# A change to a kernel

A Trainium2 kernel in raw Bass. Each change is traced through the code before it is run; then its result is given, and at the end why.

## The inputs

From the reference program:

~~~python
D_MODEL = 1024
BATCH = 1
SEQ = 512
DEPTH = 1
PLE_DIM = 256
EPS = 1e-6
GM_WIDTH = 512
GM_GROUPS = 8
GM_CHUNK = 128
HG_HEADS = 4
HG_KEY = 128
HG_VAL = 128
HG_CHUNK = 64
HG_KW = HG_HEADS * HG_KEY
HG_VW = HG_HEADS * HG_VAL
IN_SPLITS = [GM_WIDTH, GM_WIDTH, HG_KW, HG_KW, HG_VW, HG_VW, D_MODEL, D_MODEL]
IN_COLS = sum(IN_SPLITS)
N_GROUPS = 4
EXP_PER_GROUP = 8
N_EXPERTS = N_GROUPS * EXP_PER_GROUP
TOP_K = 2
D_EXPERT = 512
MOE_BLOCK = 128
CHUNK = 64
Q_BLOCK = 128
SB_HEADS = 8
SB_HEAD_DIM = 64
SB_WIDTH = SB_HEADS * SB_HEAD_DIM
GLA_HEADS = 4
GLA_KEY_WIDTH = D_MODEL // 2
GLA_VALUE_WIDTH = D_MODEL
GLA_DK = GLA_KEY_WIDTH // GLA_HEADS
GLA_DV = GLA_VALUE_WIDTH // GLA_HEADS
GLA_GATE_RANK = 16
GLA_GATE_TAU = 16.0
D_FF = 4 * D_MODEL
SPLIT_SIZES = (SB_WIDTH, SB_WIDTH, SB_WIDTH,
               GLA_KEY_WIDTH, GLA_KEY_WIDTH, GLA_VALUE_WIDTH, GLA_VALUE_WIDTH, GLA_GATE_RANK,
               D_MODEL, D_MODEL)
_drawn_inputs = setup_inputs
def setup_inputs(seed=0):
    out = dict(first_inputs(seed))
    for name, value in second_inputs(seed + 1).items():
        if name != "x":
            out[name + "_2"] = value
    return out
def setup_inputs(seed=0):
    import zlib
    import numpy as np
    out = dict(_drawn_inputs(seed))
    spreads = {}
    factors = {'gm_ln_g': 8.0,
     'gm_ln_b': 27.722,
     'hg_lb_param': 4.399,
     'g_ple': 5.382,
     'norm_mix_2': 3.531,
     'b_gate_up_2': 3.983,
     'gla_norm_2': 21.502,
     'norm_mlp_2': 10.646,
     'norm_final_2': 8.046}
    for name, (base, spread) in spreads.items():
        noise = np.random.default_rng([zlib.crc32(name.encode()), seed]).standard_normal(out[name].shape)
        drawn = base * np.exp(spread * noise) if base else spread * noise
        out[name] = __import__('jax').numpy.asarray(drawn.astype(out[name].dtype))
    for name, factor in factors.items():
        out[name] = (out[name] * factor).astype(out[name].dtype)
    return out
~~~

## The kernel

This version passes the check below. Parts that the changes do not touch are left out, as marked.

~~~python
from contextlib import ExitStack
import concourse.bass as bass
from concourse import mybir
ALU = mybir.AluOpType
ACT = mybir.ActivationFunctionType
F32 = mybir.dt.float32
F32R = mybir.dt.float32r
I32 = mybir.dt.int32
AX = mybir.AxisListType
ds = bass.ds
P = 128
EPS = 1e-6
HUGE = 3.0e38
class Gemm:
    def __init__(self, after, units, chunks, taker, ktiles=4, tiles=4):
        self.taker, self.after = taker, after
# ... lines 17 to 37 left out
def two_blocks(nc, A, out):
    T, D = A["x"].shape[1:]
    NT, KT = T // P, D // P
# ... lines 41 to 45 left out
    HC = 64
# ... lines 47 to 80 left out
    HALVES = 2
    PARTS = 7
    FH = FF // HALVES
    g_ff = []
    last = g_out2
    for _ in range(HALVES):
# ... lines 87 to 91 left out
    with ctx:
# ... lines 93 to 157 left out
        xn_at = {0: F + 8, 1: 41, 2: F + 36, 6: F + 40}
        xn_at = {n: at(f"xn_{n}", page, [P, NT, D]) for n, page in xn_at.items()}
        xn_at.update({n: xn_at[2] for n in (3, 4, 5)})
        gain = at("gain", F + 48, [P, D])
# ... lines 162 to 189 left out
        rs_hi, rs_lo = (at(f"rs_{half}", F + 42 + n, [P, T], F32R) for n, half in enumerate(("hi", "lo")))
# ... lines 191 to 282 left out
        rg_hi, rg_lo = (at(f"rg_{half}", F + 36 + n, [P, T], F32R) for n, half in enumerate(("hi", "lo")))
# ... lines 284 to 304 left out
        w_hi_done, w_lo_done = sem("w_hi_done"), sem("w_lo_done")
# ... lines 306 to 308 left out
        out_act, out_dve = sem("out_act"), sem("out_dve")
        n_sd = sem("n_sd")
        n_xn, n_tp, n_hi, n_lo = sem("n_xn"), sem("n_tp"), sem("n_hi"), sem("n_lo")
        gain_in, gain_2_in, gain_4_in = sem("gain_in"), sem("gain_2_in"), sem("gain_4_in")
# ... lines 313 to 369 left out
        mlp_left = sem("mlp_left")
        last_root, last_left = sem("last_root"), sem("last_left")
# ... lines 372 to 382 left out
        def rows_count(n, t):
            return n * NT + t + 1
# ... lines 385 to 387 left out
        def taken(g):
            return out_act if g.taker == "act" else out_dve
# ... lines 390 to 397 left out
        def loaded(h, buffers, k):
            base, per = {"one": (1, ONE_LOADS), "sum": (1, SUM_LOADS), "added": (KT, ADDS),
# ... lines 400 to 404 left out
        def early(t):
            return slice(0, 512) if t < 2 else slice(512, D)
        def late(t):
            return slice(512, D) if t < 2 else slice(0, 512)
# ... lines 409 to 411 left out
        def added(h, n, j):
            return g_ff[h][1].tile0 + 4 + 2 * n + j + 1
        def step(h, v):
            return split_count(g_ff[h][1].chunk0 + v)
# ... lines 416 to 438 left out
        def _(sp):
            def load_chunk(c, s, w, cols, kc, ktiles=4):
                if isinstance(c, int):
                    if c >= 2:
                        sp.wait_ge(w_lo_done, split_count(c - 2))
                else:
                    sp.wait_ge(w_lo_done, split_count(c - 2))
# ... lines 446 to 460 left out
            def load_gain(n, g):
                if n in (2, 4):
                    dst, done = (gain_2, gain_2_in) if n == 2 else (gain_4, gain_4_in)
                    sp.dma_start(dst[:, :], g.rearrange("(o d) -> o d", o=1).broadcast_to([P, D])).then_inc(done, 16)
# ... lines 465 to 467 left out
                elif n:
                    sp.wait_ge(n_xn, NT * (2 if n == 3 else n))
                sp.dma_start(gain[:, :], g.rearrange("(o d) -> o d", o=1).broadcast_to([P, D]))\
                    .then_inc(gain_in, 16)
# ... lines 472 to 475 left out
            for b, done in ((0, first_rows_in), (1, w_loaded[0])):
                rows = w_in[b * 2 * P:(b + 1) * 2 * P, 512:2 * 512]
                sp.dma_start(w_stage[0][:, 2 * b:2 * b + 2, :], rows.rearrange("(k p) n -> p k n", p=P)).then_inc(done, 16)
# ... lines 479 to 497 left out
            def load_piece(j, e0, dst=None, done=None):
# ... lines 499 to 506 left out
                dst, done = (ring[j], ring_in[j // 2]) if dst is None else (dst, done)
                sp.dma_start(dst[:, :, :].rearrange("p k n -> p (k n)"), rows.rearrange("p k n -> p (k n)"))\
                    .then_inc(done, 16)
# ... lines 510 to 512 left out
            sp.wait_ge(w_lo_done, split_count(g_out.chunk1 - 1))
# ... lines 514 to 550 left out
                        with sp.Fori(0, PAIRS) as i:
                            for j in range(12):
                                piece_used(i + r * PAIRS - 1, j, whole=True)
                                load_piece(j, i * 2)
                        sp.wait_ge(spread_done, r * (8 * PAIRS) + 8 * PAIRS)
                        sp.sem_inc(wait_carrier, 1)
            sp.wait_ge(up_done, 4 * PAIRS)
            load_gain(2, A["g_ple"][0])
            sp.dma_start(pg_stage[:, :, :], A["w_pg"][0, 512:D, 0:512].rearrange("(k p) n -> p k n", p=P))\
                .then_inc(w_loaded[1], 16)
            load_unit(g_pg, 1, A["w_pg"][0], 512)
            sp.wait_ge(spread_done, 8 * PAIRS)
            load_gain(3, A["g_final"])
            load_gain(4, A["norm_mix_2"][0])
            w_in2 = A["w_in_2"][0]
            load_unit(g_sv, 0, w_in2, 2 * 512)
            sp.wait_ge(low_pad, 2)
            sp.dma_start(low_f[:, :, 0:GR], w_in2[:, 9 * 512:9 * 512 + GR]
                         .rearrange("(k p) n -> p k n", p=P)).then_inc(low_in, 16)
            for low in (0, 32, 64, 96):
                sp.dma_start(gate_up[low:low + GR, :], A["w_gate_up_2"][0]).then_inc(low_in, 16)
            load_units(g_gv, w_in2, 5 * 512)
            load_units(g_qk, w_in2, 0)
            for u, col in enumerate((3, 4, 7, 8)):
                load_unit(g_gla, u, w_in2, col * 512)
            load_units(g_gates, w_in2, 9 * 512 + GR)
            load_units(g_psb, A["w_proj_sb_2"][0], 0)
            for s in range(2):
                sp.wait_ge(gates_stored[s], 16 * KT)
            sp.wait_ge(gl_o, KT)
            for gates, half, done in ((gs_fm, gates_dram[0:KT], sb_gate_in),
                                      (gg_fm, gates_dram[KT:2 * KT], gla_gate_in)):
                sp.dma_start(gates[:, :, :], half.rearrange("k p t -> p k t")).then_inc(done, 16)
            load_units(g_pgla, A["w_proj_gla_2"][0], 0)
            load_units(g_out2, A["w_out_2"][0], 0)
            load_gain(5, A["norm_mlp_2"][0])
            for h, (up, down) in enumerate(g_ff):
                w_up = A["w_ff1_2"][0]
                load_unit(up, 0, w_up, h * FH)
                load_unit(up, 1, w_up, h * FH + 512)
                if h == 0:
                    sp.wait_ge(n_sd, rows_count(5, NT - 1))
                    sp.wait_ge(n_lo, lows_before(5) + 2 * NT)
                else:
                    sp.wait_ge(w_lo_done, step(h - 1, 13))
                for kc in range(2):
                    sp.dma_start(b_sum[kc][:, :, :], weight_block(h, 0, 1, kc)).then_inc(b_sum_in[kc], 16)
                load_unit(up, 2, w_up, h * FH + 2 * 512)
                sp.dma_start(b_one[1][:, :, :], weight_block(h, 0, 1, 0)).then_inc(b_one_in[1], 16)
                sp.dma_start(b_far[:, :, :], weight_block(h, 0, 1, 1)).then_inc(b_one_in[0], 16)
                load_unit(up, 3, w_up, h * FH + 3 * 512)
                for kc in range(2):
                    sp.wait_ge(w_lo_done, split_count(up.chunk1 - 2 + kc))
                    sp.dma_start(w_stage[kc][:, :, :], weight_block(h, 0, 0, kc)).then_inc(w_loaded[kc], 16)
                for kc in range(2):
                    sp.wait_ge(w_lo_done, step(h, kc))
                    sp.dma_start(w_stage[kc][:, :, :], weight_block(h, 1, 0, kc)).then_inc(w_loaded[kc], 16)
                sp.wait_ge(part_low, PARTS * h + 3)
                sp.wait_ge(hid_summed, 4 * h + S4)
                sp.dma_start(b_one[0][:, :, :], weight_block(h, 1, 1, 0)).then_inc(b_one_in[0], 16)
                sp.wait_ge(w_lo_done, step(h, 8))
                sp.dma_start(b_one[1][:, :, :], weight_block(h, 1, 1, 1)).then_inc(b_one_in[1], 16)
                for kc in range(2):
                    sp.sem_inc(w_loaded[kc], 16 * (PARTS - STAGE_LOADS))
            sp.wait_ge(hid_sq, hid_count(HALVES, 0))
# ... lines 616 to 622 stand in the diff
        @block.gpsimd
        def _(pool):
            own = Chain(pool, pool_own)
            pool.memset(eps_col[:, :], EPS).then_inc(const_pool, 1)
            pool.memset(one_col[:, :], 1.0).then_inc(const_pool, 1)
            own.did(pool.memset(ident[:, :], 0.0))
            own.did(pool.memset(earlier[:, :], 1.0))
            own.did(pool.memset(group_one[:, :], 0.0))
            own.did(pool.iota(level_mask[:, 0, :], pattern=[[0, P]], base=0, channel_multiplier=1))
            own.did(pool.iota(level_mask[:, 1, :], pattern=[[1, P]], base=0, channel_multiplier=0))
            own.settle()
            pool.affine_select(out=ident[:, :], in_=ident[:, :], compare_op=ALU.not_equal, fill=1.0,
                               base=0, pattern=[[-1, P]], channel_multiplier=1).then_inc(const_pool, 1)
            pool.affine_select(out=earlier[:, :], in_=earlier[:, :], compare_op=ALU.is_gt, fill=0.0,
                               base=0, pattern=[[1, P]], channel_multiplier=-1).then_inc(const_pool, 1)
            pool.memset(ones[:, :], 1.0).then_inc(const_pool, 1)
            own.did(pool.memset(root_power[:, :], -0.5))
            opts = dict(allow_small_or_imprecise_dtypes=True)
            own.did(pool.iota(iota_row[:, :], pattern=[[1, P]], base=0, channel_multiplier=0, **opts))
            own.did(pool.iota(iota_place[:, :], pattern=[[1, P]], base=FIRST_PLACE, channel_multiplier=0, **opts))
            own.did(pool.iota(token_col[:, :], pattern=[[P, NT]], base=FIRST_PLACE, channel_multiplier=1, **opts))
            own.did(pool.iota(first_place[:, :], pattern=[[0, PAIRS], [SLOTS, 2]], base=FIRST_PLACE,
                              channel_multiplier=0, **opts))
            own.did(pool.memset(b_sp[:, :], 0.0))
            for low in (0, 32):
                own.settle()
                own.did(pool.memset(group_one[low:low + GG, :], 1.0))
            own.settle()
            pool.sem_inc(r_pool, 1)
            pool.wait_ge(const_dve, 1)
            pool.affine_select(out=level_mask[:, 2, :], in_=level_mask[:, 2, :], compare_op=ALU.is_gt,
                               fill=0.0, base=0, pattern=[[1, P]], channel_multiplier=-1)\
                .then_inc(const_pool, 1)
            for low in (0, 32):
                mine = group_one[low:low + GG, :]
                own.did(pool.affine_select(out=mine, in_=mine, compare_op=ALU.is_ge, fill=0.0, base=0,
                                           pattern=[[1, GW]], channel_multiplier=-GD))
                own.settle()
                own.did(pool.affine_select(out=mine, in_=mine, compare_op=ALU.is_ge, fill=0.0, base=GD - 1,
                                           pattern=[[-1, GW]], channel_multiplier=GD))
                own.settle()
            pool.sem_inc(bias_split, 1)
            pool.wait_ge(w_loaded[1], 16)
            pool.dma_start(lb_par[:, :, :], A["hg_lb_param"].rearrange("l (h p) -> p l h", p=P),
                           allow_slow_non_contiguous=True).then_inc(params_in, 16)
            pool.dma_start(hg_gain[:, :], A["hg_norm_g"][0].rearrange("(h p) -> p h", p=P),
                           allow_slow_non_contiguous=True).then_inc(params_in, 16)
            pool.dma_start(gate_bias[:, :], A["b_gate_up_2"][0].rearrange("(h p) -> p h", p=P),
                           allow_slow_non_contiguous=True).then_inc(params_in, 16)
            pool.dma_start(gla_gain[:, :], A["gla_norm_2"][0].rearrange("(h p) -> p h", p=P),
                           allow_slow_non_contiguous=True).then_inc(params_in, 16)
            pool.dma_start(w_sp[:, :, :], A["gm_w_sp"][0].rearrange("g t s -> t g s")).then_inc(params_in, 16)
            for low in (0, 32):
                pool.dma_start(b_sp[low:low + GG, :], A["gm_b_sp"][0]).then_inc(params_in, 16)
            for t, name in ((ln_g, "gm_ln_g"), (ln_b, "gm_ln_b")):
                pool.dma_start(t[:, :], A[name].broadcast_to([P, GW])).then_inc(params_in, 16)
            pool.wait_ge(params_in, 16 * 9)
            pool.affine_select(out=w_sp[:, :, :], in_=w_sp[:, :, :], compare_op=ALU.is_ge, fill=0.0,
                               base=0, pattern=[[0, GG], [-1, P]], channel_multiplier=1)\
                .then_inc(wsp_masked, 1)
            pool.wait_ge(ya_done, NH)
            pool.memset(attT[:, :, :, :], 0.0).then_inc(att_zero, 1)
            for t in range(NT):
                pool.wait_ge(hg_att_out, 3 * (t + 1))
# ... lines 687 to 697 left out
            pool.wait_ge(n_sd, rows_count(2, NT - 1))
# ... lines 699 to 701 left out
            pool.wait_ge(n_sd, rows_count(3, NT - 1))
# ... lines 703 to 705 left out
            for t in range(NT):
                mine = slice(t, t + 1)
                pool.wait_ge(n_sd, rows_count(4, t))
# ... lines 709 to 753 left out
            def add_block(h, kc, k, dst, block):
                pool.wait_ge(b_added[kc], loaded(h, "added", k - 1))
                pool.dma_start(dst[:, :, :], block, accum_op=ALU.add).then_inc(b_added[kc], 16)
            for h in range(HALVES):
# ... lines 758 to 772 left out
        def _(act):
# ... lines 774 to 790 left out
            def sum_squares(n, t):
                own.did(act.activation(xn_at[n][:, t, :], x[:, t, :], ACT.Square, accum_out=ssq[:, t:t + 1]))
# ... lines 793 to 797 left out
            def first_high(b, done):
                act.wait_ge(done, 16)
# ... lines 800 to 910 left out
            def half_square(u, t, sums):
                half = slice(u * 512, (u + 1) * 512)
                return act.activation(squared[t % 3][:, :], x[:, t, half], ACT.Square, scale=float(D) ** -0.5,
                                      accum_out=sums[:, t:t + 1])
            def root(t):
                act.wait_ge(out_dve, g_out.tile0 + 4 + NT + t + 1)
# ... lines 917 to 926 left out
            def row_high(t):
                act.activation(xn_hi[:, t, :], xn_at[1][:, t, :], ACT.Copy).then_inc(xn_hi_done, 1)
            act.wait_ge(w_lo_done, split_count(g_out.chunk1 - 1))
            for t in range(NT):
                act.wait_ge(out_dve, g_out.tile0 + 4 + t + 1)
# ... lines 932 to 953 left out
            def experts_act(r):
                def rows(n, first=False):
                    xg_by_row = by_row(xg_of(n, r))
                    for b in range(2):
# ... lines 958 to 960 left out
                        count = P // 4 if first and b else P // 2
                        act.activation(xg_by_row[:, b * (P // 2):b * (P // 2) + count, :],
                                       mb[b][:, 0:count * KT].rearrange("s (q k) -> s q k", k=KT), ACT.Copy)\
# ... lines 964 to 1038 left out
            def row_squares(rows, u, t, sums, junk):
                half = slice(u * 512, (u + 1) * 512)
                return act.activation(junk[:, t, half], rows[:, t, half], ACT.Square, scale=float(D) ** -0.5,
# ... lines 1042 to 1045 left out
            def squares_xg(u, t):
                if u:
                    act.wait_ge(x_ple, NT + 2 * t + 2)
                else:
                    act.wait_ge(n_xn, rows_count(3, t))
                row_squares(xg_tm, u, t, ms_xg, xn_at[4]).then_inc(n_sd, 1)
# ... lines 1052 to 1257 left out
            def step_split_hi(h, v):
                down = g_ff[h][1]
                if v < 4:
                    act.wait_ge(w_loaded[v % 2], loaded(h, "stage", v // 2 + 1))
                elif v in (10, 11):
                    act.wait_ge(b_one_in[v % 2], loaded(h, "one", 2))
                else:
                    act.wait_ge(b_added[v % 2], loaded(h, "added", {2: 2, 3: 4, 4: 3, 6: 5}[v // 2]))
                act.wait_ge(pe_tiles, (down.chunk0 + v - 1) * 4)
                act.activation(w_hi[v % 2][:, :, :], step_stage[v][:, :, :], ACT.Copy).then_inc(w_hi_done, 1)
            def negate(dst, src):
                act.activation(dst[:, :, :], src[:, :, :], ACT.Copy, scale=-1.0).then_inc(b_negated, 1)
            for h, (up, down) in enumerate(g_ff):
                if h:
                    split_hi(up.chunk0, 0)
                split_hi(up.chunk0 + 1, 1)
                if h == 0:
                    for t in range(NT):
                        mlp_squares(t)
                    own.settle()
                    act.sem_inc(n_sd, NT)
                for u in range(up.units):
                    if u + 1 < up.units:
                        split_hi(up.chunk0 + 2 * u + 2, 0)
                    else:
                        step_split_hi(h, 0)
                    if u == 2:
                        part_split_hi(h, 0)
                    relu_unit(h, u)
                    if u + 1 < up.units:
                        split_hi(up.chunk0 + 2 * u + 3, 1)
                    if u == 1:
                        for kc in range(2):
                            act.wait_ge(b_sum_in[kc], loaded(h, "sum", 1))
                            negate(b_sum[kc], b_sum[kc])
                    elif u == 2:
                        for kc, block in enumerate((b_one[1], b_far)):
                            act.wait_ge(b_one_in[1 - kc], loaded(h, "one", 1))
                            negate(block, block)
                step_split_hi(h, 1)
                part_split_hi(h, 1)
                step_split_hi(h, 2)
                for n in range(PARTS - 2):
                    step_split_hi(h, 2 * n + 3)
                    part_split_hi(h, n + 2)
                    if n == 0:
                        act.wait_ge(w_lo_done, step(h, 2))
                        act.wait_ge(b_added[0], loaded(h, "added", 2))
                        negate(w_stage[0], b_sum[0])
                    step_split_hi(h, 2 * n + 4)
                    if n == 0:
                        act.wait_ge(w_lo_done, step(h, 3))
                        act.wait_ge(b_added[1], loaded(h, "added", 2))
                        negate(w_stage[1], b_sum[1])
                    elif n in (1, 2):
                        act.wait_ge(w_lo_done, step(h, n + 3))
                        negate(b_sum[n - 1], b_sum[n - 1])
                if h + 1 < HALVES:
                    step_split_hi(h, 13)
            def last_half(u, t, sums):
                return act.activation(last_squared[:, u, t, :], x[:, t, (late if u else early)(t)], ACT.Square,
                                      scale=float(D) ** -0.5, accum_out=sums[:, t:t + 1])
            act.wait_ge(part_low, PARTS * HALVES)
            for t in range(NT):
                act.wait_ge(out_dve, added(HALVES - 1, 1 if t < 2 else 4, t % 2))
                own.did(last_half(0, t, ssq))
            own.settle()
# ... lines 1325 to 1340 stand in the diff
            def split_lo(c, s, ktiles=4):
                dve.wait_ge(w_hi_done, split_count(c))
                dve.tensor_tensor(w_lo[s][:, 0:ktiles, :], w_stage[s][:, 0:ktiles, :],
                                  w_hi[s][:, 0:ktiles, :].bitcast(F32), ALU.subtract).then_inc(w_lo_done, 1)
            def split_los(g):
                n = g.units * g.chunks // 2
                if n == 1:
                    for s in range(2):
                        split_lo(g.chunk0 + s, s, g.ktiles)
                    return
                with dve.Fori(0, n) as i:
                    for s in range(2):
                        split_lo(i * 2 + g.chunk0 + s, s, g.ktiles)
            def rest(dst, src, hi):
                return dve.tensor_tensor(dst, src, hi.bitcast(F32), ALU.subtract)
            own_gain = {2: (gain_2, gain_2_in), 4: (gain_4, gain_4_in)}
            def scale_rows(n, t):
                gains, gains_in = own_gain.get(n, (gain, gain_in))
                if t == 0:
                    dve.wait_ge(gains_in, 16 * (1 if n in own_gain else n + 1 - sum(m < n for m in own_gain)))
                dve.wait_ge(n_sd, rows_count(n, t))
                own.did(dve.reciprocal(rstd[:, t:t + 1], rstd[:, t:t + 1]))
                own.settle()
                dst = x if n == 3 else xn_at[n]
                dve.scalar_tensor_tensor(dst[:, t, :], x[:, t, :], rstd[:, t:t + 1], gains[:, :],
                                         ALU.mult, ALU.mult).then_inc(n_xn, 1)
            def evac_unit(last_chunk, put):
                for j in range(4):
                    dve.wait_ge(pe_tiles, last_chunk * 4 + j + 1)
                    put(j)
            dve.wait_ge(const_pool, 5)
            dve.wait_ge(pool_own, 5)
            dve.tensor_tensor(level_mask[:, 2, :], level_mask[:, 0, :], level_mask[:, 1, :],
                              ALU.bitwise_xor).then_inc(const_dve, 1)
            def first_low(b):
                half = slice(2 * b, 2 * b + 2)
                dve.wait_ge(w_hi_done, b + 1)
                rest(w_lo[0][:, half, :], w_stage[0][:, half, :], w_hi[0][:, half, :]).then_inc(w_lo_done, 1)
            def turned_low(t, b):
                q = 2 * t + b
                dve.wait_ge(n_hi, q + 1)
                rest(act_lo[:, 4 * b:4 * b + 4, t * P:(t + 1) * P], mb[q % 4][:, :].rearrange("p (k t) -> p k t", k=4),
                     act_hi[:, 4 * b:4 * b + 4, t * P:(t + 1) * P]).then_inc(n_lo, 1)
            scale_rows(0, 0)
            for b in range(2):
                first_low(b)
                turned_low(0, b)
            scale_rows(0, 1)
            for t in range(1, NT):
                if t + 1 < NT:
                    scale_rows(0, t + 1)
                for b in range(2):
                    turned_low(t, b)
            split_lo(1, 1)
            dve.wait_ge(const_pool, 6)
            own.did(dve.tensor_copy(order_xor[:, :], level_mask[:, 2, :]))
            for n in range(LEVELS):
                own.settle()
                own.did(dve.tensor_scalar(level_mask[:, n, :], order_xor[:, :], n, None, ALU.arith_shift_right))
            own.settle()
            own.did(dve.tensor_scalar(level_mask[:, :, :], level_mask[:, :, :], 1, None, ALU.is_equal))
            dve.wait_ge(params_in, 16 * 9)
            dve.tensor_tensor(lb_neg[:, :], lb_par[:, 0, :], lb_par[:, 1, :], ALU.subtract).then_inc(const_dve, 1)
            dve.wait_ge(lb_sig, 1)
            own.did(dve.tensor_scalar(lb_neg[:, :], lb[:, :], -1.0, None, ALU.add))
# ... lines 1406 to 1467 left out
            half = [P, NH * NT, HC]
            dve.tensor_tensor(k2[:, 0::2, :], k2[:, 0::2, :], dl[:, 1::2, :].broadcast_to(half), ALU.mult)\
                .then_inc(hg_scaled, 1)
            dve.tensor_tensor(q2[:, 1::2, :], q2[:, 1::2, :], dl[:, 0::2, :].broadcast_to(half), ALU.mult)\
# ... lines 1472 to 1491 left out
            def gate_tile(dst, k, j):
                return dve.tensor_tensor(dst[:, k, :], dst[:, k, :], gb[j][:, :], ALU.mult).then_inc(out_dve, 1)
# ... lines 1494 to 1514 left out
            for u in range(2):
                def both(j, u=u):
                    gate_tile(gb_fm, 4 * u + j, j)
                    dve.wait_ge(out_dve, g_upb.tile0 + 4 + 4 * u + j + 1)
# ... lines 1519 to 1529 left out
            evac_unit(g_out.chunk0 + 1, lambda j: add_tile(0, j).then_inc(out_dve, 1))
            split_lo(g_out.chunk0 + 3, 1)
            def output_row(t, before):
                dve.wait_ge(pe_tiles, (g_out.chunk0 + 2) * 4 + before)
                add_tile(1, t).then_inc(out_dve, 1)
            def row_low(t):
                dve.wait_ge(xn_hi_done, t + 1)
                rest(xn_lo[:, t, :], xn_at[1][:, t, :], xn_hi[:, t, :]).then_inc(xn_lo_done, 1)
# ... lines 1538 to 1624 left out
            def add_spread(n, u, t, half, bank):
                dve.wait_ge(spread_done, n * 8 + (u + 1))
                xt = x[:, t, half * 512:(half + 1) * 512]
                dve.tensor_tensor(xt, xt, bank[:, :], ALU.add).then_inc(moe_added, 1)
            def experts_dve(r):
# ... lines 1630 to 1662 left out
                def outputs_low(i, n):
                    for b in range(2):
                        dve.wait_ge(y_hi_out, n * 2 + (b + 1))
                        half = slice(b * 512, (b + 1) * 512)
                        dve.scalar_tensor_tensor(y_lo_sb[:, half], gb[1 + b][:, :], slot_gate[:, col(i)],
                                                 y_hi_sb[:, half].bitcast(F32), ALU.mult, ALU.subtract)\
# ... lines 1669 to 1698 left out
                def last_pair():
# ... lines 1700 to 1712 left out
                    for u, (t, half, bank) in enumerate(FINAL):
                        add_spread(n, u, t, half, bank)
# ... lines 1715 to 1727 left out
            def gained(t):
                dve.tensor_tensor(xn_at[2][:, t, :], x[:, t, :], gain_2[:, :], ALU.mult).then_inc(n_xn, 1)
# ... lines 1730 to 1748 left out
            rest(w_lo[1][:, :, :], pg_stage[:, :, :], w_hi[1][:, :, :]).then_inc(w_lo_done, 1)
            split_lo(g_pg.chunk0 + 2, 0)
            def embed(u, j):
                half = slice(u * 512, (u + 1) * 512)
                dve.wait_ge(out_act, g_pg.tile0 + 4 + 4 * u + j + 1)
                own.did(dve.tensor_tensor(ple_tm[:, j, half], ple_tm[:, j, half], sg_t[j][:, :], ALU.mult))
                own.settle()
                dve.tensor_tensor(x[:, j, half], x[:, j, half], ple_tm[:, j, half], ALU.add).then_inc(x_ple, 1)
            def final_gain(u, j):
                half = slice(u * 512, (u + 1) * 512)
                if u == j == 0:
                    dve.wait_ge(gain_in, 48)
                dve.wait_ge(x_ple, NT + 2 * j + 1 if u else j + 1)
                dve.tensor_tensor(xg_tm[:, j, half], x[:, j, half], gain[:, half], ALU.mult)\
                    .then_inc(x_ple if u else n_xn, 1)
            def both_norms(t):
# ... lines 1765 to 1767 left out
                dve.scalar_tensor_tensor(xn_at[4][:, t, :], xg_tm[:, t, :], both_rstd[:, t:t + 1], gain_4[:, :],
                                         ALU.mult, ALU.mult).then_inc(n_xn, 1)
# ... lines 1770 to 1965 left out
            for u in range(2):
                def mix(j, u=u):
                    gate_tile(gg_fm, 4 * u + j, j)
                    dve.wait_ge(out_dve, g_pgla.tile0 + 4 + 4 * u + j + 1)
# ... lines 1970 to 1978 left out
                    rest(mix_lo[:, k, :], gs_fm[:, k, :], mix_hi[:, k, :]).then_inc(y_lo, 1)
                if u == 0:
                    split_lo(g_out2.chunk0, 0)
            def gained_half(u, t):
                half = slice(u * 512, (u + 1) * 512)
                if u == t == 0:
                    dve.wait_ge(gain_in, 64)
                dve.wait_ge(out_dve, g_out2.tile0 + 4 + NT * u + t + 1)
                dve.tensor_tensor(xn_at[5][:, t, half], x[:, t, half], gain[:, half], ALU.mult)\
                    .then_inc(n_xn if u else mlp_left, 1)
            def gained_half_low(b, t):
                dve.wait_ge(n_hi, turned_before(5) + NT * b + t + 1)
                mine = act_hi[:, 4 * b:4 * b + 4, t * P:(t + 1) * P]
                rest(act_lo[:, 4 * b:4 * b + 4, t * P:(t + 1) * P],
                     mb[t][:, :].rearrange("p (k t) -> p k t", k=4), mine).then_inc(n_lo, 1)
            def output_half(u, t):
                dve.wait_ge(pe_tiles, 4 * (g_out2.chunk0 + 2 * u + 1) + t + 1)
                add_tile(u, t).then_inc(out_dve, 1)
                gained_half(u, t)
            split_lo(g_out2.chunk0 + 2, 0)
            for t in range(NT):
                output_half(0, t)
            split_lo(g_out2.chunk0 + 3, 1)
            for t in range(3):
                gained_half_low(0, t)
            split_lo(g_ff[0][0].chunk0, 0)
            gained_half_low(0, 3)
            output_half(1, 0)
            for t in range(1, NT):
                output_half(1, t)
                gained_half_low(1, t - 1)
            gained_half_low(1, 3)
            def add_part(h, n, j):
                own.settle()
                dve.wait_ge(pe_tiles, 4 * (g_ff[h][1].chunk0 + 2 * n + 1) + 2 * j + 2)
                if n in (1, 4, 5):
                    dve.wait_ge(out_dve, added(h, {1: 0, 4: 3, 5: 2}[n], j))
                q, u = part_quarter[n]
                t = 2 * q + j
                xt = x[:, t, u * 512:(u + 1) * 512]
                dve.scalar_tensor_tensor(xt, part_bank[n][j][:, :], mlp_scale[:, t:t + 1], xt, ALU.mult, ALU.add)\
                    .then_inc(out_dve, 1)
            def hidden_unit(h, u):
                for j in range(4):
                    dve.wait_ge(out_act, g_ff[h][0].tile0 + 4 + 4 * u + j + 1)
                    dve.tensor_tensor(hidden[:, 4 * u + j, :], relu_t[j % 2][:, :], relu_t[j % 2][:, :], ALU.mult)\
                        .then_inc(hid_sq, 1)
            def part_split_lo(h, n):
                dve.wait_ge(part_high, PARTS * h + n + 1)
                rest(part_lo[n % 2][:, :, :], part_operand[n], part_hi[n % 2][:, :, :]).then_inc(part_low, 1)
            def step_split_lo(h, v):
                dve.wait_ge(w_hi_done, step(h, v))
                rest(w_lo[v % 2][:, :, :], step_stage[v][:, :, :], w_hi[v % 2][:, :, :]).then_inc(w_lo_done, 1)
            def sum_three(h):
                dve.wait_ge(hid_sq, hid_count(h, 2))
                dve.wait_ge(part_low, PARTS * h + 1)
                dve.tensor_tensor(a21, a11, a21, ALU.subtract).then_inc(hid_summed, 1)
            def sum_two(h):
                dve.wait_ge(hid_sq, hid_count(h, 4))
                dve.wait_ge(hid_summed, 4 * h + S3)
                dve.tensor_tensor(s_two[:, :, :], a22, a21, ALU.subtract).then_inc(hid_summed, 1)
            def sum_one(h):
                dve.wait_ge(hid_summed, 4 * h + S2)
                dve.tensor_tensor(a11, s_two[:, :, :], a11, ALU.add).then_inc(hid_summed, 1)
# ... lines 2043 to 2048 stand in the diff
                    if u + 1 < up.units:
                        split_lo(up.chunk0 + 2 * u + 2, 0)
                    else:
                        step_split_lo(h, 0)
                    if u == 2:
                        part_split_lo(h, 0)
                        sum_three(h)
                    hidden_unit(h, u)
                    if u + 1 < up.units:
                        split_lo(up.chunk0 + 2 * u + 3, 1)
                step_split_lo(h, 1)
                part_split_lo(h, 1)
                step_split_lo(h, 2)
                sum_two(h)
                if h == 0:
                    dve.wait_ge(n_sd, rows_count(5, NT - 1))
                    own.did(dve.tensor_scalar(mlp_scale[:, :], ssq[:, :], EPS, None, ALU.add))
                    own.settle()
                    own.did(dve.reciprocal(mlp_scale[:, :], mlp_scale[:, :]))
                for n in range(PARTS - 2):
                    step_split_lo(h, 2 * n + 3)
                    part_split_lo(h, n + 2)
                    add_part(h, n, 0)
                    step_split_lo(h, 2 * n + 4)
                    add_part(h, n, 1)
                    if n == 0:
                        sum_one(h)
                    elif n == 1:
# ... lines 2077 to 2102 stand in the diff
                            parts=False):
                hi, lo = w_hi[s], w_lo[s]
                if j == 0 and not parts:
                    pe.wait_ge(w_lo_done, split_count(chunk))
                if kc == 0:
                    pe.wait_ge(taken(g), tile + 1)
                    before = g.after
                    if before and before.taker != g.taker and not (isinstance(tile, int) and tile >= g.tile0 + 4):
                        pe.wait_ge(taken(before), before.tile1 + j + 1)
                cols = slice(j * P, (j + 1) * P)
                for k in range(g.ktiles):
                    if parts and k % 2 == 0:
                        pe.wait_ge(w_lo_done, k // 2 + 1)
                    ka = base[kc] + k
                    if fm:
                        passes = ((hi[:, k, cols], a_hi[:, ka, :]), (hi[:, k, cols], a_lo[:, ka, :]),
                                  (lo[:, k, cols], a_hi[:, ka, :]))
                    else:
                        passes = ((a_hi[:, ka, cols], hi[:, k, :]), (a_hi[:, ka, cols], lo[:, k, :]),
                                  (a_lo[:, ka, cols], hi[:, k, :]))
                    for n_pass, (left, right) in enumerate(passes):
                        ins = pe.matmul(gb[j][:, :], left, right, start=(kc == 0 and k == 0 and n_pass == 0),
                                        stop=(kc == g.chunks - 1 and k == g.ktiles - 1 and n_pass == 2))
                ins.then_inc(pe_tiles, 1)
            def multiply(g, i, per_body, ready, after, **operand):
                for u in range(per_body):
                    for kc in range(g.chunks):
                        n = u * g.chunks + kc
                        for j in range(4):
                            ready(kc, j)
                            tile_passes(g, i * (g.chunks * per_body) + (g.chunk0 + n),
                                        i * (4 * per_body) + (g.tile0 + 4 * u + j), n % 2, kc, j, **operand)
                    after(u)
            def gemm(g, ready=lambda kc, j: None, after=lambda u: None, **operand):
                per_body = 2 if g.chunks == 1 else 1
                if g.units == per_body:
                    multiply(g, 0, per_body, ready, after, **operand)
                    return
                with pe.Fori(0, g.units // per_body) as i:
                    multiply(g, i, per_body, ready, after, **operand)
            def turn(dst, src, rows=P):
                return pe.transpose(dst, src, ident[0:rows, 0:rows])
            def turn_rows(n, t):
                pe.wait_ge(n_xn, rows_count(n, t))
                for b in range(2):
                    q = 2 * t + b
                    if q >= 4:
                        pe.wait_ge(*((n_hi, turned_before(n) + q - 3) if n == 1 else (n_lo, lows_before(n) + q - 3)))
                    for k in range(4):
                        ins = turn(mb[q % 4][:, k * P:(k + 1) * P], xn_at[n][:, t, (4 * b + k) * P:(4 * b + k + 1) * P])
                    ins.then_inc(n_tp, 1)
            def first_norm_and_product(g):
                def first(j):
                    pe.wait_ge(n_lo, 2 * j + 1)
                    tile_passes(g, g.chunk0, g.tile0 + j, 0, 0, j, fm=False, parts=(j == 0))
                turn_rows(0, 0)
                for _ in range(6):
                    pe.matmul(gb[3][:, 0:P], ident[:, :], ident[:, :], start=True, stop=True, skip_group_check=True)
                first(0)
                turn_rows(0, 1)
                turn_rows(0, 2)
                first(1)
                turn_rows(0, 3)
                first(2)
                first(3)
# ... lines 2168 to 2179 left out
            def half_split(count):
                return lambda kc, j: j == 0 and pe.wait_ge(y_lo, count + 4 * (kc + 1))
            for sem_out in (out_act, out_dve):
# ... lines 2183 to 2313 left out
            def experts_pe(r):
                def gather(n, first=False):
# ... lines 2316 to 2325 left out
                    if first:
# ... lines 2327 to 2336 left out
                        for dst, cols, done in first_parts:
                            for t in range(NT):
                                ins = first_rows(xn_lo, t, dst, cols)
                            ins.then_inc(done, 1)
# ... lines 2341 to 2359 left out
                def spread(n, t, half, bank):
                    half = slice(half * 512, (half + 1) * 512)
                    for part in (y_hi_sb, y_lo_sb):
                        ins = pe.matmul(bank[:, :], selT[:, t * P:(t + 1) * P], part[:, half],
# ... lines 2364 to 2452 left out
                def last_pair():
# ... lines 2454 to 2482 left out
                    for u, (t, half, bank) in enumerate(FINAL):
                        if u % NT == 0:
                            pe.wait_ge(y_lo_out, n * 2 + half + 1)
                        spread(n, t, half, bank)
# ... lines 2487 to 2503 left out
            def embedding_tile(i):
# ... lines 2505 to 2509 left out
                cols, half = slice(j * P, (j + 1) * P), slice(u * 512, (u + 1) * 512)
                for k in range(PD // P):
                    for n, (left, right) in enumerate(((pT_hi, ple_hi), (pT_hi, ple_lo), (pT_lo, ple_hi))):
                        ins = pe.matmul(gb[j][:, :], left[:, k, cols], right[:, k, half], start=(k == 0 and n == 0),
# ... lines 2514 to 2604 left out
            def gates_tiles(first, count):
                for i in range(first, first + count):
# ... lines 2607 to 2682 left out
            def turn_half(b, t):
                pe.wait_ge(*((n_xn, rows_count(5, t)) if b else (mlp_left, t + 1)))
                if b:
                    pe.wait_ge(n_lo, lows_before(5) + t + 1)
                for k in range(4):
                    ins = turn(mb[t][:, k * P:(k + 1) * P], xn_at[5][:, t, (4 * b + k) * P:(4 * b + k + 1) * P])
# ... lines 2689 to 2711 left out
            def part_passes(h, up, down, n, kc, j):
                v = 2 * n + kc
                if j == 0:
                    pe.wait_ge(w_lo_done, step(h, v))
                if kc == 0:
                    if n in (0, 3):
                        pe.wait_ge(out_act, up.tile1 + (n == 3) * 2 + j + 1)
                    elif n == 1 and h:
                        pe.wait_ge(out_dve, added(h - 1, 1, j))
                    elif n > 1:
                        pe.wait_ge(out_dve, added(h, bank_before[n], j))
# ... lines 2723 to 2731 left out
            for h, (up, down) in enumerate(g_ff):
                if h == 0:
                    first_up(up)
                else:
                    gemm(up, fm=True, ready=lambda kc, j, h=h: kc == 0 and pe.wait_ge(out_dve, added(h - 1, *last_add[j])))
# ... lines 2737 to 2759 left out
~~~

## The check

Each version is built for the chip and then run in the instruction-level simulator with its race detector on. The run must end, and the outputs must be finite and agree with the reference within bounds. A version can fail by a data race, a semaphore race, a deadlock, NaN or inf, wrong values, a read of memory that it has not written, or a refusal by the build. The simulator fills memory that was never written with NaN and refuses most reads of bytes that still belong to an earlier tile.

## Change 1, to the kernel above

~~~diff
--- before.py
+++ after.py
@@ -616,7 +616,7 @@
             load_gain(6, A["norm_final_2"])
             out_dram = out[0].rearrange("(t p) d -> t p d", p=P)
             for t in range(NT):
-                for half, done, count in ((late(t), n_xn, rows_count(6, t)), (early(t), last_left, NT + t + 1)):
+                for half, done, count in ((late(t), n_xn, rows_count(6, t)), (early(t), last_left, t + 1)):
                     sp.wait_ge(done, count)
                     sp.dma_start(out_dram[t][:, half], xn_at[6][:, t, half]).then_inc(out_stored, 16)
             sp.wait_ge(out_stored, 16 * 2 * NT)
@@ -1325,16 +1325,24 @@
             own.did(act.activation(root_bias[:, :], ssq[:, :], ACT.Identity, bias=eps_col[:, 0:1]))
             own.settle()
             step_split_hi(HALVES - 1, 13)
-            for t in range(NT):
+            def last_root_of(t):
                 act.wait_ge(out_dve, added(HALVES - 1, 5 if t < 2 else 6, t % 2))
                 own.did(last_half(1, t, half_ms))
                 own.settle()
                 act.activation(rstd[:, t:t + 1], half_ms[:, t:t + 1], ACT.Sqrt, bias=root_bias[:, t:t + 1])\
                     .then_inc(n_sd, 1)
-                act.wait_ge(last_left, t + 1)
+            def last_scale(t):
+                act.wait_ge(mlp_left, NT + t + 1)
                 act.wait_ge(last_root, t + 1)
                 act.activation(xn_at[6][:, t, early(t)], xn_at[6][:, t, early(t)], ACT.Copy, scale=rstd[:, t:t + 1])\
                     .then_inc(last_left, 1)
+            last_root_of(0)
+            last_root_of(1)
+            last_scale(0)
+            last_scale(1)
+            for t in (2, 3):
+                last_root_of(t)
+                last_scale(t)
         @block.vector
         def _(dve):
             own = Chain(dve, dve_own)
@@ -2043,6 +2051,10 @@
             def sum_four(h):
                 dve.wait_ge(part_low, PARTS * h + 2)
                 dve.tensor_tensor(a12, a12, s_two[:, :, :], ALU.subtract).then_inc(hid_summed, 1)
+            def early_gain(t):
+                dve.wait_ge(out_dve, added(HALVES - 1, 1 if t < 2 else 4, t % 2))
+                dve.tensor_tensor(xn_at[6][:, t, early(t)], x[:, t, early(t)], gain[:, early(t)], ALU.mult)\
+                    .then_inc(mlp_left, 1)
             for h, (up, down) in enumerate(g_ff):
                 split_lo(up.chunk0 + 1, 1)
                 for u in range(up.units):
@@ -2077,26 +2089,37 @@
                         sum_four(h)
                 for j in range(2):
                     add_part(h, 5, j)
+                if h + 1 == HALVES:
+                    dve.wait_ge(gain_in, 80)
+                    dve.wait_ge(w_lo_done, step(h, 12))
+                    for t in range(2):
+                        early_gain(t)
                 step_split_lo(h, 13)
                 if h + 1 < HALVES:
                     split_lo(g_ff[h + 1][0].chunk0, 0)
                     for j in range(2):
                         add_part(h, 6, j)
-            dve.wait_ge(gain_in, 80)
-            dve.wait_ge(w_lo_done, step(HALVES - 1, 13))
-            for t in range(NT):
-                dve.wait_ge(out_dve, added(HALVES - 1, 1 if t < 2 else 4, t % 2))
-                dve.tensor_tensor(xn_at[6][:, t, early(t)], x[:, t, early(t)], gain[:, early(t)], ALU.mult)\
-                    .then_inc(last_left, 1)
-            for t in range(NT):
-                if t >= 2:
-                    add_part(HALVES - 1, 6, t - 2)
+            def root_inverted(t):
                 dve.wait_ge(n_sd, rows_count(6, t))
                 own.did(dve.reciprocal(rstd[:, t:t + 1], rstd[:, t:t + 1]))
                 own.settle()
                 dve.sem_inc(last_root, 1)
+            def late_rows(t):
                 dve.scalar_tensor_tensor(xn_at[6][:, t, late(t)], x[:, t, late(t)], rstd[:, t:t + 1], gain[:, late(t)],
                                          ALU.mult, ALU.mult).then_inc(n_xn, 1)
+            for t in range(2):
+                root_inverted(t)
+            for t in range(2):
+                late_rows(t)
+            dve.wait_ge(w_lo_done, step(HALVES - 1, 13))
+            for t in (2, 3):
+                early_gain(t)
+            add_part(HALVES - 1, 6, 0)
+            root_inverted(2)
+            add_part(HALVES - 1, 6, 1)
+            late_rows(2)
+            root_inverted(3)
+            late_rows(3)
         @block.tensor
         def _(pe):
             def tile_passes(g, chunk, tile, s, kc, j, fm, a_hi=act_hi, a_lo=act_lo, base=(0, 4, 8, 12),
~~~

### Trace

1. The diff, hunk by hunk.
 - SP output: the `early` store waits `last_left` at `t + 1` instead of `NT + t + 1`.
 - ACT tail: the loop becomes `last_root_of(t)` (`last_squared`, `half_ms`, `rstd`, `n_sd`) and `last_scale(t)` (`xn_at[6]` early half, waits on `mlp_left` and `last_root`, increments `last_left`). The order is root 0, root 1, scale 0, scale 1, root 2, scale 2, root 3, scale 3.
 - DVE: the new `early_gain(t)` writes `xn_at[6][:, t, early(t)]` and increments `mlp_left`.
 - DVE, h = 1: after `add_part(h, 5, j)` come waits on `gain_in` 80 and `w_lo_done` step 12, then `early_gain` for t = 0, 1, then `step_split_lo(h, 13)`.
 - DVE tail: `root_inverted` 0, 1; `late_rows` 0, 1; wait for step 13; `early_gain` 2, 3; part 6 adds interleaved with roots 2, 3 and late rows 2, 3.

2. `last_left`. The removed DVE increments gave 1 to 4 and ACT gave 5 to 8. Now only ACT increments it in the printed code, giving 1 to 4 in order t = 0..3. SP waits 1, 2, 3, 4. ScalarE is strict FIFO according to the Trainium skill's page on PSUM, so value t + 1 comes from `last_scale(t)`. The old ACT wait on `last_left` is gone, so ACT does not wait for its own later count.

3. `mlp_left`. `gained_half` increments it only for u = 0, four times through `output_half(0, t)`: values 1 to 4. `early_gain` adds 5 to 8, and ACT waits `NT + t + 1` = 5, 6, 7, 8. Can the new increments satisfy the old PE wait `mlp_left, t + 1` wrongly? Those PE waits belong to the turn before the MLP, and DVE reaches `early_gain` only after `add_part(1, 5, 1)` waited for `pe_tiles` of the second half. The PE waits are past by then, and every printed increment is on DVE. Users of this semaphore in omitted lines cannot be checked.

4. `gain_in` 80, now earlier. Shared-gain loads are n = 0, 1, 3, 5, 6, which is 5 × 16 = 80. Could SP be stuck behind something DVE does only after this wait? Before `load_gain(6)` SP waits at most for `w_lo_done` step(1, 8), `part_low` 7 + 3 and `hid_summed` in the loop, then `hid_sq` at `hid_count(HALVES, 0)`, and in the printed branch `n_xn` at 24. DVE has produced step 12, part 6 of `part_low`, all sums and all hidden squares by this point. SP does not need step 13, so there is no cycle.

5. `early_gain(0)` and `(1)` reading x. `early(0)` is columns 0:512. It waits for `added(1, 1, t)`. `add_part` waits pair part 1 with 0, 4 with 3 and 5 with 2; ACT's old sums use part 1 for this quarter and part 5 or 6 for the late ones. Part 5 touches columns 512:D of rows 0, 1, and part 6 touches the late half of rows 2, 3. Nothing later writes the early quarters. For t = 2, 3 the wait is `added(1, 4, t % 2)`, already met by value when reached. These reads have completed producers.

6. Destination bytes, the main suspicion. A `[P, T]` fp32 buffer takes one page (`rs_hi`, `rs_lo` are one page apart), so a page is 2 KiB. `xn_at[6]` starts at F + 40; a row of D floats is 2 pages. Rows 0, 1 occupy F + 40..43 and rows 2, 3 F + 44..47. `gain` at F + 48 lies beyond. Formerly all rows waited for step 13; now rows 0, 1 need only step 12. Is `step_stage[13]` possibly in F + 40..43? The definitions of `b_sum` and `step_stage` are in omitted lines. The printed code shows steps 4 and 5 followed by `negate(b_sum[n - 1], b_sum[n - 1])`, steps 12 and 13 using the fifth add, and SP reloading `b_sum` only after `step(h - 1, 13)`. That fits `b_sum[0]` for step 12 and `b_sum[1]` for step 13, each 4 × 512 × 4 = 8 KiB = 4 pages. The row split 0, 1 against 2, 3 fits those sizes exactly, but the addresses remain unseen.

7. Other owners of those bytes at the earlier time. The old step 13 wait also implied `pe_tiles` at `(chunk0 + 12) * 4`, because ACT's high split waits for it. `add_part(1, 5, 1)` waits `4 * (chunk0 + 11) + 2 + 2`, the same number, so PE protection is not reduced. For step 12's stage, ACT waited for `b_added[0]` at the fifth add and its own read precedes `w_hi_done`. DVE's read is completed by the explicit `w_lo_done` wait. This closes the WAR for that stage. `late_rows(0)` and `(1)` write the same two rows. Rows 2, 3 are written only after the step 13 wait.

8. Deadlock in the tail, run by hand. DVE issues early gains 0, 1 (`mlp_left` 6), then waits in `step_split_lo(1, 13)` for ACT. ACT needs `part_low` 14 (done), `out_dve` through part 4 (done), `b_added[1]` and the `pe_tiles` of step 7, none depending on later DVE work. ACT then sees part 5 added and runs roots 0, 1: `n_sd` 25, 26. DVE waits 25 and 26 and raises `last_root` to 1, 2. ACT scales 0, 1, then waits `added(1, 6, 0)`. DVE runs late rows, early gains 2, 3 (`mlp_left` 8), and part 6 j = 0 once PE finishes. ACT gives `n_sd` 27; DVE inverts, `last_root` 3. ACT scales row 2 with `mlp_left` 7 met. DVE's second add needs only PE. ACT gives 28, DVE inverts, `last_root` 4. Everything ends.

9. Same-engine hazards. The VectorE page of the Trainium skill warns that the DRAIN does not make a read-after-write safe. `late_rows(t)` reads `rstd` column t after the `own.settle()` in `root_inverted(t)`. It reads x late halves whose adds ACT saw before raising `n_sd`: part 5 for t = 0, 1, part 6 for t = 2, 3. On ACT, `half_ms` is read after `own.settle()`. `rstd` columns are disjoint across rows, and `last_root` orders DVE's reciprocal before ACT's scale. ACT then never writes a column DVE still reads.

10. Values, stores and operands. Each early half gets x × gain and then × rstd once; each late half the fused form once. `n_xn` rises 25..28 in row order, as SP waits. DVE's early half and late half of a row are disjoint columns. `tensor_tensor` takes two SBUF full-partition inputs, as before.

11. Weighing. Semaphore counts, the moved waits and the tail ordering all hold. The riskiest new access is the `early_gain` write of rows 0, 1 before step 13 is split; `dve.wait_ge(w_lo_done, step(h, 12))` closes it if `step_stage[12]` owns F + 40..43, which the sizes suggest and no printed line contradicts. A pass is expected; the residual risk is a data race at that write.

Verdict before the run: it passes the check (chance of passing: 84 in 100).

### Result

The version passed the check. It also gave the right result on a Trainium2 chip.

## Why change 1 passed

A near version failed with a semaphore race:

~~~text
SemaphoreRace: Activation (I-2819) waits for semaphore $249 last_left >= 3, which can be met by Activation (I-2817) (incremented it to 3) and also by DVE (I-5118) (incremented it to 4), DVE (I-5120) (incremented it to 5): on hardware the wait may pass after either.
~~~

From that version to this one:

~~~diff
--- before.py
+++ after.py
@@ -617,5 +617,5 @@
             out_dram = out[0].rearrange("(t p) d -> t p d", p=P)
             for t in range(NT):
-                for half, done, count in ((late(t), n_xn, rows_count(6, t)), (early(t), last_left, NT + t + 1)):
+                for half, done, count in ((late(t), n_xn, rows_count(6, t)), (early(t), last_left, t + 1)):
                     sp.wait_ge(done, count)
                     sp.dma_start(out_dram[t][:, half], xn_at[6][:, t, half]).then_inc(out_stored, 16)
@@ -1333,5 +1333,5 @@
                     .then_inc(n_sd, 1)
             def last_scale(t):
-                act.wait_ge(last_left, 2 * t + 1)
+                act.wait_ge(mlp_left, NT + t + 1)
                 act.wait_ge(last_root, t + 1)
                 act.activation(xn_at[6][:, t, early(t)], xn_at[6][:, t, early(t)], ACT.Copy, scale=rstd[:, t:t + 1])\
@@ -2055,5 +2055,5 @@
                 dve.wait_ge(out_dve, added(HALVES - 1, 1 if t < 2 else 4, t % 2))
                 dve.tensor_tensor(xn_at[6][:, t, early(t)], x[:, t, early(t)], gain[:, early(t)], ALU.mult)\
-                    .then_inc(last_left, 1)
+                    .then_inc(mlp_left, 1)
             for h, (up, down) in enumerate(g_ff):
                 split_lo(up.chunk0 + 1, 1)
~~~

The change lets DVE gain rows 0 and 1 early while ACT scales rows as they come. The early half of a row is written by DVE, then by ACT, then stored by SP. Here each handover has a semaphore with one incrementing engine. `.then_inc(mlp_left, 1)` in `early_gain` adds 5 to 8 after the four `gained_half` increments, and ACT waits `NT + t + 1`. Only ACT raises `last_left`, to 1 to 4, and SP waits `t + 1`.

In the near version both DVE and ACT raised `last_left`. DVE's gains 0 and 1 gave 2, and ACT's wait `2 * t + 1` for row 1 was 3. The third increment could be ACT's scale of row 0 or DVE's gain of row 2, which nothing orders after that scale or after the wait. The message names this: "incremented it to 3" by Activation, "also by DVE". That the DVE ids are gains 2 and 3 is likely. The rule is that an increment which a wait did not count, but which could help meet it in place of one that it counted, must be ordered after that wait or after the increments that it counted. The old kernel shared `last_left` safely: DVE issued all four gains before any `last_root`, which ACT awaited before its first increment. Any harm of the near version on a chip was not run.

The trace in hindsight. The forecast was right. Steps 2 and 3 decided it: `last_left` has only ACT's increments 1 to 4, and `mlp_left` runs 1 to 4, then 5 to 8, all from DVE. Recounted: `gain_in` 5 × 16 = 80; `n_sd` and `n_xn` 25 to 28; `4 * (chunk0 + 11) + 4` equals ACT's `(chunk0 + 12) * 4`. Step 6 guessed that step 13 uses `b_sum[1]` and that step 12's block lies under rows 0 and 1; step 5's column quarters rest on the unprinted `part_quarter`. The pass settles those doubts for the simulator, and the chip run gave the right result. Step 11 ranked the buffer write as riskiest, while the near run broke on the shared count.

To carry over. When a change interleaves two engines that raise one semaphore in formerly ordered phases, list for each wait value which increments could reach it; if one that the wait does not count is ordered neither after the wait nor after those it counts, give each producer its own semaphore, and recount the earlier increments of any semaphore reused.
